# A change to a kernel

A Trainium2 kernel in Tile. Each change is traced through the code before it is run; then its result is given, and at the end why.

## The inputs

From the reference program:

~~~python
D_MODEL = 1024
BATCH = 1
SEQ = 512
DEPTH = 1
ML_HEADS = 4
ML_HEAD_DIM = 128
ML_WIDTH = ML_HEADS * ML_HEAD_DIM
ML_CHUNK = 128
CONV_WIDTH = 4
ATT_Q_HEADS = 8
ATT_KV_HEADS = 2
ATT_HEAD_DIM = 64
ATT_WIDTH = ATT_Q_HEADS * ATT_HEAD_DIM
ATT_KV_WIDTH = ATT_KV_HEADS * ATT_HEAD_DIM
WINDOW = 128
ROPE_THETA = 10000.0
D_MIX = ML_WIDTH + ATT_WIDTH
COL_SIZES = (2 * ML_WIDTH, ML_WIDTH, ML_WIDTH, ML_HEADS, ML_HEADS, ATT_WIDTH, ATT_KV_WIDTH, ATT_KV_WIDTH)
SPLIT_POINTS = tuple(sum(COL_SIZES[:i + 1]) for i in range(len(COL_SIZES) - 1))
D_IN_PROJ = sum(COL_SIZES)
N_GROUPS = 4
EXPERTS_PER_GROUP = 8
N_EXPERTS = N_GROUPS * EXPERTS_PER_GROUP
TOP_K_INNER = 2
D_EXPERT = 256
LN_EPS = 1e-5
ALPHA = (2.0 * DEPTH) ** 0.25
BETA = (8.0 * DEPTH) ** -0.25
kernel_name = "hymba_mlstm_swa_hiermoe_deepnorm"
~~~

The reference program's inputs, by name, type and shape:

~~~text
x: float32 [1, 512, 1024]
w_in: float32 [1, 1024, 2824]
conv_w: float32 [1, 4, 1024]
conv_b: float32 [1, 1024]
mlstm_gate_bias: float32 [1, 2, 4]
mlstm_norm_w: float32 [1, 512]
attn_sinks: float32 [1, 8]
w_out: float32 [1, 1024, 1024]
ln1_w: float32 [1, 1024]
ln1_b: float32 [1, 1024]
w_group_router: float32 [1, 1024, 4]
b_group_router: float32 [1, 4]
w_expert_router: float32 [1, 1024, 32]
b_expert_router: float32 [1, 32]
w_exp_gate: float32 [1, 32, 1024, 256]
w_exp_up: float32 [1, 32, 1024, 256]
w_exp_down: float32 [1, 32, 256, 1024]
ln2_w: float32 [1, 1024]
ln2_b: float32 [1, 1024]
~~~

## The kernel

This version passes the check below. Parts that the changes do not touch are left out, as marked.

~~~python
from itertools import chain
import numpy as np
import concourse.bass as bass
import concourse.tile as tile
from concourse import mybir
from concourse._compat import with_exitstack
from concourse.masks import make_identity
F32 = mybir.dt.float32
F32R = mybir.dt.float32r
BF16 = mybir.dt.bfloat16
F16 = mybir.dt.float16
I32 = mybir.dt.int32
U32 = mybir.dt.uint32
AF = mybir.ActivationFunctionType
OP = mybir.AluOpType
AX = mybir.AxisListType
ENG = mybir.EngineType
T = 512
DM = 1024
NCH = 4
P = 128
DIN = 2824
NE = 32
DE = 256
CAP = 64
NBLK = 48
ALPHA = 2.0 ** 0.25
EPS = 1e-5
BIG = 200000.0
SLOT = 1056
N0, NM, NR, NX = 12, 18, 10, 0
XPAIRS = 1
NV = 2
def ap_of(src, offset, dims):
    return bass.AP(tensor=src.tensor, offset=src.offset + offset, ap=dims)
@with_exitstack
def layer_kernel(ctx, tc, x, w_in, conv_w, conv_b, gate_bias, norm_w, sinks, w_out, ln1_w, ln1_b,
                 w_gr, b_gr, w_er, b_er, w_gate, w_up, w_down, ln2_w, ln2_b, cos_t, sin_t, out,
                 dbg=None):
    nc = tc.nc
    V, A, G, TE, SP = nc.vector, nc.scalar, nc.gpsimd, nc.tensor, nc.sync
    C = ctx.enter_context(tc.tile_pool(name="consts", bufs=1))
    W = ctx.enter_context(tc.tile_pool(name="small", bufs=2))
    PS = ctx.enter_context(tc.tile_pool(name="psum", bufs=1, space=bass.MemoryType.PSUM))
    DR = ctx.enter_context(tc.tile_pool(name="dram", bufs=1, space=bass.MemoryType.DRAM))
    ctx.enter_context(tc.manual_schedule(engines={ENG.SP}))
    pools = {}
    def open_pool(key, n, size, side):
        cm = tc.tile_pool(name=key, bufs=n, side=side, reuse_waits="tile")
        pools[key] = (cm, cm.__enter__(), size)
    def close_pool(key):
        pools.pop(key)[0].__exit__(None, None, None)
    def slot(name, dt=F32, pool="mix"):
        _, p_, n = pools[pool]
        return p_.tile([P, n], dt, tag="s", name=name)
    free = []
    def open_ring(key, n, side):
        open_pool(key, n, DM, side)
        free.extend([key] * n)
    def rslot(name):
        key = free.pop(0)
        return slot(name, pool=key)[:, :DM], key
    open_ring("ring0", N0, "left")
    open_pool("mix", NM, SLOT, "left")
    open_pool("wr", NR, SLOT, "left")
    open_pool("xt", 8, DM, "right")
    def bank(name, n=512, tag="m"):
        return PS.tile([P, n], F32, tag=tag, name=name, bufs={"m": 4, "t": 2, "pj": 2}[tag])
    def show(name, ap):
        if dbg is not None and name in dbg:
            SP.dma_start(dbg[name], ap)
    x2 = x.rearrange("b s d -> (b s) d")
    o2 = out.rearrange("b s d -> (b s) d")
    win = w_in[0]
    yd = DR.tile([2 * T, DM], F32, name="yd")
    COLS = [(2048, 264), (2312, 256), (2568, 256)] + [(256 * i, 256) for i in range(8)]
    raws = {}
    def load_w(i):
        c0, n = COLS[i]
        r = []
        for h in range(2):
            t = slot("wraw", pool="wr")[:, :4 * n].rearrange("p (j n) -> p j n", j=4)
            SP.dma_start(t, ap_of(win, h * 512 * DIN + c0, [[DIN, P], [P * DIN, 4], [1, n]]))
            r.append(t)
        raws[i] = r
    xc = []
    for c in range(NCH):
        t = slot("xc")[:, :DM]
        SP.dma_start(t, x2[c * P:(c + 1) * P])
        xc.append(t)
        if c == 0:
            load_w(0)
    ident = C.tile([P, P], F32, name="ident")
    make_identity(nc, ident)
    def bload(t, src, n):
        G.dma_start(t, ap_of(src, 0, [[0, P], [1, n]]))
        return t
    gbias = bload(C.tile([P, 8], F32, name="gbias"), gate_bias, 8)
    def par(*steps):
        steps = list(steps)
        while steps:
            for g in list(steps):
                if next(g, True):
                    steps.remove(g)
    def split(hi, lo, src, eng=V):
        A.activation(hi, src, AF.Copy)
        eng.tensor_tensor(lo, src, hi, op=OP.subtract)
    def mm3(o, lh, ll, rh, rl, start, stop):
        TE.matmul(o, lh, rh, start=start, stop=False)
        TE.matmul(o, ll, rh, start=False, stop=False)
        TE.matmul(o, lh, rl, start=False, stop=stop)
    def rsqrt(o, v, n):
        G.tensor_scalar(o, v, EPS, None, op0=OP.add)
        G.tensor_tensor(o, o, mhalf[:, 0:n], op=OP.pow)
    def ln_apply(xin, st, w, b, xo):
        mv = W.tile([P, 2], F32, name="lnmv")
        V.bn_aggr(mv, st)
        rs = W.tile([P, 1], F32, name="lnrs")
        rsqrt(rs, mv[:, 1:2], 1)
        for h in range(2):
            hs = slice(h * 512, (h + 1) * 512)
            V.scalar_tensor_tensor(xin[:, hs], xin[:, hs], mv[:, 0:1], w[:, hs], op0=OP.subtract,
                                   op1=OP.mult)
            V.scalar_tensor_tensor(xo[:, hs], xin[:, hs], rs, b[:, hs], op0=OP.mult, op1=OP.add)
    xh = [slot("xh", F32R, "xt").rearrange("p (j n) -> p j n", j=2) for _ in range(4)]
    xl = [slot("xl", F32R, "xt").rearrange("p (j n) -> p j n", j=2) for _ in range(4)]
    def x_t(c):
        for g in range(2):
            p_ = bank("xt", tag="t").rearrange("p (j n) -> p j n", j=4)
            for j in range(4):
                k = g * 4 + j
                TE.transpose(p_[:, j], xc[c][:, k * P:(k + 1) * P], ident)
            for h in range(2):
                q = g * 2 + h
                split(xh[q][:, :, c * P:(c + 1) * P], xl[q][:, :, c * P:(c + 1) * P],
                      p_[:, 2 * h:2 * h + 2])
    ws = {}
    def split_w(i):
        raw = raws.pop(i)
        n = COLS[i][1]
        r = []
        for h in range(2):
            hi = slot("wh", F32R, "wr")[:, :4 * n].rearrange("p (j n) -> p j n", j=4)
            lo = slot("wl", F32R, "wr")[:, :4 * n].rearrange("p (j n) -> p j n", j=4)
            split(hi, lo, raw[h])
            r.append((hi, lo))
        ws[i] = r
    def xs_mm(o, i, c):
        for j in range(8):
            hi, lo = ws[i][j // 4]
            cs = slice(c * P, (c + 1) * P)
            mm3(o, xh[j // 2][:, j % 2, cs], xl[j // 2][:, j % 2, cs], hi[:, j % 4], lo[:, j % 4],
                j == 0, j == 7)
    tq = {}
# ... lines 155 to 157 left out
    gates = C.tile([P, NCH, 8], F32, name="gates")
    def unit_att(i, c):
# ... lines 160 to 167 left out
        elif i == 1:
            A.copy(tq[c][:, off:off + n], p_[:, :n])
        else:
            A.copy(tq[c][:, off:648], p_[:, :648 - off])
            A.copy(av[:, c], p_[:, 648 - off:n])
    qk = [slot("qk")[:, :DM].rearrange("p (j n) -> p j n", j=2) for _ in range(4)]
    def qk_of(m):
        return qk[m // 2][:, m % 2]
    def unit_qk(m):
        i, half = 3 + m // 2, m % 2
# ... lines 178 to 191 left out
        V.scalar_tensor_tensor(qk_of(m), th, 1.0, acc, op0=OP.add, op1=OP.mult)
# ... lines 193 to 196 left out
    def unit_v(i, h):
        hf = i - 7
        p_ = bank("pj", tag="pj").rearrange("p (c n) -> p c n", c=2)
        for a in range(2):
            xs_mm(p_[:, a], i, 2 * h + a)
        A.copy(va[h][:, :, 2 * hf:2 * hf + 2, 0:128], p_.rearrange("p c (h d) -> p c h d", h=2))
    def unit_o(i, h):
        hf = i - 9
        hs = slice(hf * 256, (hf + 1) * 256)
        p_ = bank("pj", tag="pj").rearrange("p (c n) -> p c n", c=2)
        for a in range(2):
            xs_mm(p_[:, a], i, 2 * h + a)
        A.activation(og[h][:, :, hs], p_, AF.Tanh, scale=0.5)
        V.scalar_tensor_tensor(og[h][:, :, hs], og[h][:, :, hs], 1.0,
                               nw[:, None, hs].to_broadcast([P, 2, 256]), op0=OP.add, op1=OP.mult)
# ... lines 212 to 222 left out
        cs = cosd[:, c].rearrange("p (t d) -> p t d", t=2)
# ... lines 224 to 236 left out
    def att_t(c):
        s = rq[c]
        p_ = bank("qt", tag="t").rearrange("p (j n) -> p j n", j=4)
        for j in range(4):
            TE.transpose(p_[:, j], s[:, j * P:(j + 1) * P], ident)
        A.copy(attT[c // 2][:, c % 2], p_)
        p2 = bank("kt", tag="t").rearrange("p (j n) -> p j n", j=4)
        for v in range(2):
            TE.transpose(p2[:, v], s[:, 512 + v * P:512 + (v + 1) * P], ident)
        A.copy(kT[:, :, c * P:(c + 1) * P], p2[:, 0:2])
    def att_s(c, v):
        if v == 0:
            pr[c] = slot("pr")[:, :DM].rearrange("p (h n) -> p h n", h=8)
            den[c] = W.tile([P, 5, 8], F32, name="den")
# ... lines 251 to 282 left out
    def att_p(c, v):
        p_ = bank("pt", tag="t").rearrange("p (h n) -> p h n", h=4)
        for h in range(4):
            TE.transpose(p_[:, h], pr[c][:, 4 * v + h], ident)
        t = slot("pT")[:, :DM].rearrange("p (t h n) -> p t h n", t=2, h=4)
        pT[c, v] = t
        V.tensor_mul(t[:, 1], p_, triu[:, None].to_broadcast([P, 4, P]))
        if c:
            V.tensor_mul(t[:, 0], p_, kprev[:, None].to_broadcast([P, 4, P]))
    def att_o(c):
        p_ = bank("av")
        for t in ((0, 1) if c else (1,)):
            for v in range(2):
                TE.matmul(p_[64 * v:64 * v + 64], av[:, c - 1 + t, 64 * v:64 * v + 64],
                          pT[c, v][:, t].rearrange("p h n -> p (h n)"),
                          start=(t == 0 or c == 0), stop=(t == 1))
        A.copy(attT[c // 2][:, c % 2], p_.rearrange("p (g n) -> p g n", g=4))
# ... lines 300 to 305 left out
    mcol = C.tile([P, 4], F32, name="mcol")
    tok = C.tile([P, 4, NCH, 4], F32, name="tok")
    dec = C.tile([P, NCH, 4], F32, name="dec")
    V.memset(mcol, 0.0)
    def gates_lf():
        f = gates[:, :, 4:8]
        u = W.tile([P, NCH, 4], F32, name="glf")
        V.scalar_tensor_tensor(u, f, -1.0, f, op0=OP.mult, op1=OP.min)
        A.activation(u, u, AF.Exp)
        A.activation(u, u, AF.Ln, bias=1.0)
        V.scalar_tensor_tensor(lfp[:, :, 0:4], f, 0.0, u, op0=OP.min, op1=OP.subtract)
        V.tensor_copy(ip[:, :, 0:4], gates[:, :, 0:4])
    def gates_rows():
        l2 = lfp.rearrange("p c h -> p (c h)")
        p_ = bank("gr", tag="t")
        TE.matmul(p_[:, 0:P], l2, triu, start=True, stop=True)
        TE.matmul(p_[:, P:2 * P], ip.rearrange("p c h -> p (c h)"), ident, start=True, stop=False)
        TE.matmul(p_[:, P:2 * P], l2, ntriu, start=False, stop=True)
        ab, ta = row[0], row[1]
        V.tensor_copy(ab, p_[:, 0:P])
        V.tensor_copy(ta, p_[:, P:2 * P])
        cm = row[2]
        V.tensor_tensor_scan(cm, ta, ta, -3e38, op0=OP.max, op1=OP.max)
        for c in range(NCH - 1):
            r = slice(32 * c, 32 * c + 4)
            V.scalar_tensor_tensor(mcol[32 * c + 32:32 * c + 36, 0:1], cm[r, P - 1:P], mcol[r, 0:1],
                                   ab[r, P - 1:P], op0=OP.max, op1=OP.add)
        V.tensor_scalar(cm, cm, mcol[:, 0:1], None, op0=OP.max)
        V.tensor_scalar(mcol[:, 1:2], cm[:, P - 1:P], -1.0, None, op0=OP.mult)
        V.tensor_tensor(ab, ab, cm, op=OP.add)
        A.activation(row[3], cm, AF.Exp, bias=mcol[:, 0:1], scale=-1.0)
        A.activation(row[4], ab, AF.Exp, scale=-1.0)
        A.activation(row[5], ta, AF.Exp, bias=mcol[:, 1:2])
        A.activation(mcol[:, 2:3], mcol[:, 0:1], AF.Exp, bias=mcol[:, 1:2])
        V.tensor_scalar(cm, cm, -1.0, None, op0=OP.mult)
    def gates_tok():
        p_ = bank("gt", tag="t").rearrange("p (q n) -> p q n", q=4)
        for q, r in enumerate((1, 3, 4, 5)):
            TE.transpose(p_[:, q], row[r], ident)
        V.tensor_copy(tok, p_.rearrange("p q (c h) -> p q c h", c=NCH)[:, :, :, 0:4])
        V.tensor_scalar(tok[:, 3], tok[:, 3], 0.25 * 128.0 ** -0.5, None, op0=OP.mult)
        p2 = bank("gd", tag="t")
        TE.matmul(p2[:, 0:P], mcol[:, 2:3].to_broadcast([P, P]), ident, start=True, stop=True)
        V.tensor_copy(dec, p2[:, 0:P].rearrange("p (c h) -> p c h", c=NCH)[:, :, 0:4])
    st = {}
    hml = {}
    def ml_w(c):
        p_ = bank("mw").rearrange("p (h n) -> p h n", h=4)
        TE.matmul(p_, identb, negm[:, None].to_broadcast([P, 4, P]), start=True, stop=False)
        for h in range(4):
            r = 32 * c + h
            TE.matmul(p_[:, h], ident[:, r:r + 1].to_broadcast([P, P]), row[2], start=False, stop=h == 3)
        st[c] = slot("st")[:, :DM].rearrange("p (t h n) -> p t h n", t=2, h=4)
        for h in range(4):
            A.activation(st[c][:, 0, h], p_[:, h], AF.Exp, bias=tok[:, 0, c, h:h + 1])
    def ml_s(c):
        p_ = bank("ms").rearrange("p (h n) -> p h n", h=4)
        cs = slice(c * P, (c + 1) * P)
        for h in range(4):
            TE.matmul(p_[:, h], qk_of(4 + h)[:, cs], qk_of(h)[:, cs], start=True, stop=True)
        V.scalar_tensor_tensor(st[c][:, 0], p_, 0.25 * 128.0 ** -0.5, st[c][:, 0], op0=OP.mult,
                               op1=OP.mult)
        if c < NCH - 1:
            p2 = bank("mk", tag="t").rearrange("p (h n) -> p h n", h=4)
            for h in range(4):
                TE.transpose(p2[:, h], qk_of(4 + h)[:, cs], ident)
            for h in range(4):
                A.activation(st[c][:, 1, h], p2[:, h], AF.Copy, scale=tok[:, 3, c, h:h + 1])
    def ml_n(c):
        cs = slice(c * P, (c + 1) * P)
        vc = va[c // 2][:, c % 2]
        if c % 2 == 0:
# ... lines 378 to 380 left out
        sm = W.tile([P, 4, 4], F32, name="mls")
        for g in range(2):
            pi = bank("ni")[:, 0:258].rearrange("p (h d) -> p h d", h=2)
            for a in range(2):
                h = 2 * g + a
                TE.matmul(pi[:, a], st[c][:, 0, h], vc[:, h], start=True, stop=True)
            if c:
                pc = bank("nc")[:, 0:258].rearrange("p (h d) -> p h d", h=2)
                for a in range(2):
                    h = 2 * g + a
                    TE.matmul(pc[:, a], qk_of(h)[:, cs], cst[:, h], start=True, stop=True)
                for a in range(2):
                    h = 2 * g + a
                    A.activation(num[:, h], pc[:, a], AF.Copy, scale=tok[:, 1, c, h:h + 1])
                V.tensor_add(num[:, 2 * g:2 * g + 2], num[:, 2 * g:2 * g + 2], pi)
            else:
                A.copy(num[:, 2 * g:2 * g + 2], pi)
        V.scalar_tensor_tensor(sm[:, 0], num[:, :, 128], -1.0, num[:, :, 128], op0=OP.mult, op1=OP.max)
        V.tensor_max(sm[:, 0], sm[:, 0], tok[:, 2, c])
        V.reciprocal(sm[:, 0], sm[:, 0])
        V.tensor_mul(hc, num[:, :, 0:128], sm[:, 0, :, None].to_broadcast([P, 4, P]))
        bs = W.tile([P, 4, 6], F32, name="mlb")
        mv = W.tile([P, 4, 2], F32, name="mlmv")
        for h in range(4):
            V.bn_stats(bs[:, h], hc[:, h])
            V.bn_aggr(mv[:, h], bs[:, h])
        rsqrt(sm[:, 1], mv[:, :, 1], 4)
        for h in range(4):
            V.tensor_scalar(hc[:, h], hc[:, h], mv[:, h, 0:1], sm[:, 1, h:h + 1], op0=OP.subtract,
                            op1=OP.mult)
    def ml_g(c):
        hc = hml[c // 2][:, c % 2].rearrange("p h d -> p (h d)")
        V.tensor_mul(hc, hc, og[c // 2][:, c % 2])
    def ml_c(c):
        vc = va[c // 2][:, c % 2]
        for g in range(2):
            pu = bank("nu")[:, 0:258].rearrange("p (h d) -> p h d", h=2)
            for a in range(2):
                h = 2 * g + a
                TE.matmul(pu[:, a], st[c][:, 1, h], vc[:, h], start=True, stop=True)
            for a in range(2):
                h = 2 * g + a
                if c:
                    V.scalar_tensor_tensor(cst[:, h], cst[:, h], dec[:, c, h:h + 1], pu[:, a],
                                           op0=OP.mult, op1=OP.add)
                else:
                    V.tensor_copy(cst[:, h], pu[:, a])
    def load_part(e, i):
        src = (w_gate, w_up, w_down)[i // 2][0]
        a = src[e] if isinstance(e, int) else src[bass.ds(e, 1)].rearrange("o k n -> (o k) n")
        t, key = rslot("we")
        keys.append(key)
        if i >= 4:
            SP.dma_start(t, a.rearrange("(p j) n -> p j n", p=P)[:, i - 4])
        else:
            t = t.rearrange("p (j n) -> p j n", j=4)
            SP.dma_start(t, a.rearrange("(p j) n -> p j n", p=P)[:, 4 * (i % 2):4 * (i % 2) + 4])
        return t
    keys = []
    def release(p, down):
        free.extend(keys[12 * p + 8:12 * p + 12] if down else keys[12 * p:12 * p + 8])
    loads = [(p, i, b) for p in range(16) for i in range(6) for b in range(2)]
    pairs = {p: ([], []) for p in range(16)}
    def prefetch(n):
        while loads and n > 0:
            p, i, b = loads.pop(0)
            pairs[p][b].append(load_part(2 * p + b, i))
            n -= 1
    def load_pair(es):
        r = ([], [])
        for i in range(6):
            for b in range(2):
                r[b].append(load_part(es[b], i))
        return r
    def need(i):
        if i not in raws:
            load_w(i)
        split_w(i)
    with tc.manual_schedule(engines={ENG.PE, ENG.DVE, ENG.Activation}):
        x_t(0)
        need(0)
        x_t(1)
        for c in range(NCH):
            unit_att(0, c)
            if c < 2:
                x_t(c + 2)
    identb = C.tile([P, P], BF16, name="identb")
    G.tensor_copy(identb, ident)
    onesb = C.tile([P, P], BF16, name="onesb")
    G.memset(onesb, 1.0)
    def tri(name, mult, op, dt=F32, val=1.0, fill=0.0):
        t = C.tile([P, P], F32, name=name) if dt == F32 else W.tile([P, P], F32, name="trif", bufs=1)
        G.memset(t, val)
        G.affine_select(t, t, pattern=[[mult, P]], compare_op=op, fill=fill, base=0,
                        channel_multiplier=-mult)
        if dt == F32:
            return t
        u = C.tile([P, P], dt, name=name)
        G.tensor_copy(u, t)
        return u
    sink = bload(C.tile([P, 8], F32, name="sink"), sinks, 8)
    csn = slot("csn")
# ... lines 483 to 486 left out
    cw = C.tile([P, 4, 8], F32, name="cw")
    for j in range(4):
        G.dma_start(cw[:, j], ap_of(conv_w, j * DM, [[1, P], [P, 8]]))
    cb = C.tile([P, 8], F32, name="cb")
    G.dma_start(cb, ap_of(conv_b, 0, [[1, P], [P, 8]]))
    triu = tri("triu", 1, OP.is_ge)
    ktri = tri("ktri", -1, OP.is_ge, I32)
    negm = tri("negm", 1, OP.is_ge, BF16, val=0.0, fill=-1e30)
    stril = tri("stril", 1, OP.is_gt, BF16)
    ntriu = C.tile([P, P], F32, name="ntriu")
    G.tensor_scalar(ntriu, triu, -1.0, None, op0=OP.mult)
    kprev = C.tile([P, P], F32, name="kprev")
    G.tensor_scalar(kprev, triu, -1.0, 1.0, op0=OP.mult, op1=OP.add)
    nw = bload(csn[:, 512:1024], norm_w, 512)
    G.tensor_scalar(nw, nw, 0.5, None, op0=OP.mult)
    rw = C.tile([P, 8, 36], F32, name="rw")
    G.dma_start(rw[:, :, 0:4], ap_of(w_gr, 0, [[4, P], [4 * P, 8], [1, 4]]))
    G.dma_start(rw[:, :, 4:36], ap_of(w_er, 0, [[32, P], [32 * P, 8], [1, 32]]))
    rb = C.tile([P, 36], F32, name="rb")
    G.dma_start(rb[:, 0:4], ap_of(b_gr, 0, [[0, P], [1, 4]]))
    G.dma_start(rb[:, 4:36], ap_of(b_er, 0, [[0, P], [1, 32]]))
    mhalf = C.tile([P, 4], F32, name="mhalf")
    G.memset(mhalf, -0.5)
    iot = C.tile([P, 2 * P], F32, name="iot")
    G.iota(iot, pattern=[[1, 2 * P]], base=0, channel_multiplier=0, allow_small_or_imprecise_dtypes=True)
    iot64 = C.tile([P, 7], F32, name="iot64")
    G.iota(iot64, pattern=[[64, 7]], base=64, channel_multiplier=0, allow_small_or_imprecise_dtypes=True)
    destc = C.tile([P, NCH, 2], F32, name="destc")
    G.iota(destc, pattern=[[P, NCH], [T, 2]], base=1, channel_multiplier=1,
           allow_small_or_imprecise_dtypes=True)
    for i in (1, 2):
        need(i)
# ... lines 519 to 542 left out
    units += [(i, unit_o, (i, h)) for i in (9, 10) for h in range(2)]
    for u, (i, f, a) in enumerate(units):
        if i not in ws:
            need(i)
# ... lines 547 to 553 left out
    def load_wo(kt):
        t = slot("wo", pool="wr")[:, :DM]
        if kt < 4:
            SP.dma_start(t, wo[kt * P:(kt + 1) * P])
        else:
            for v in range(2):
                SP.dma_start(t[64 * v:64 * v + 64], ap_of(wo, (512 + v * 256 + (kt - 4) * 64) * DM,
                                                          [[DM, 64], [1, DM]]))
        pool = "wr" if kt >= 4 else "wo"
        hi = slot("woh", F32R, pool)[:, :DM]
        lo = slot("wol", F32R, pool)[:, :DM]
        split(hi, lo, t, V if kt >= 4 else G)
        wos[kt] = (hi, lo)
    x1, x1h, x1l, amh, mlm, pys = [], [], [], {}, {}, {}
    def pair_of(d, c, name):
        if c // 2 not in d:
            d[c // 2] = [slot(name, F32R)[:, :DM].rearrange("p (c k n) -> p c k n", c=2, k=4)
                         for _ in range(2)]
        return [t[:, c % 2] for t in d[c // 2]]
    def att_split(c):
        hi, lo = pair_of(amh, c, "ams")
        split(hi, lo, attT[c // 2][:, c % 2])
    def ml_split(c):
        p_ = bank("mt", tag="t").rearrange("p (h n) -> p h n", h=4)
        for h in range(4):
            TE.transpose(p_[:, h], hml[c // 2][:, c % 2, h], ident)
        hi, lo = pair_of(mlm, c, "mls")
        split(hi, lo, p_)
    def out_mm(c, att, halves=(0, 1)):
        hi, lo = pair_of(amh if att else mlm, c, "")
        if att:
            pys[c] = [bank("py", tag="pj" if c == 2 else "m") for _ in range(2)]
        for h in halves:
            hs = slice(h * 512, (h + 1) * 512)
            for k in range(4):
                wh, wl = wos[4 * att + k]
                mm3(pys[c][h], hi[:, k], lo[:, k], wh[:, hs], wl[:, hs], bool(att) and k == 0,
                    not att and k == 3)
    def vec(name, src, t=None):
        t = slot(name)[:, :DM] if t is None else t
        SP.dma_start(t, ap_of(src, 0, [[0, P], [1, DM]]))
        return t
    ohs = C.tile([P, NCH, NE], BF16, name="ohs")
    rsc = slot("rsc")
    oh = rsc[:, 768:1024].rearrange("p (c k e) -> p c k e", c=NCH, k=2)
    rank = C.tile([P, NCH, 2], F32, name="rank")
    idf = C.tile([P, NCH, 2], F32, name="idf")
    cola = C.tile([P, NCH, 2], F32, name="cola")
    cwt = C.tile([P, NCH, 2], F32, name="cwt")
    gl8s = [C.tile([P, 8], F32, name=f"gl8{i}") for i in range(NCH)]
# ... lines 604 to 606 left out
    def norm_a(c, halves=(0, 1)):
        xc_ = x1[c]
        if c not in n1:
            n1[c] = (W.tile([P, 2, 6], F32, name="lnst"), W.tile([P, 4], F32, name="lnmv"))
        s6, mv = n1[c]
        for h in halves:
            hs = slice(h * 512, (h + 1) * 512)
            V.scalar_tensor_tensor(xc_[:, hs], xc_[:, hs], ALPHA, pys[c][h], op0=OP.mult, op1=OP.add)
            V.bn_stats(s6[:, h], xc_[:, hs])
        if 1 in halves:
            V.bn_aggr(mv[:, 0:2], s6)
            rsqrt(mv[:, 2:3], mv[:, 1:2], 1)
# ... lines 619 to 637 left out
    def x1_split(c):
        v = x1[c].rearrange("p (q j) -> p j q", j=8)
        x1h.append(slot("x1h", F32R)[:, :DM].rearrange("p (j q) -> p j q", j=8))
        x1l.append(slot("x1l", F32R)[:, :DM].rearrange("p (j q) -> p j q", j=8))
        split(x1h[c], x1l[c], v, G)
    xts = {}
    def route_t(c):
        xt = slot("x1T")[:, :DM].rearrange("p (j n) -> p j n", j=8)
        xts[c] = xt
        for g in range(2):
            p_ = bank("rt", tag="t").rearrange("p (j n) -> p j n", j=4)
            for j in range(4):
                k = 4 * g + j
                TE.transpose(p_[:, j], x1[c][:, k * P:(k + 1) * P], ident)
            A.copy(xt[:, 4 * g:4 * g + 4], p_)
    pls = {}
    def route_m(c):
        pls[c] = bank("lg")
        for j in range(8):
            TE.matmul(pls[c][:, 0:36], xts[c][:, j], rw[:, j], start=j == 0, stop=j == 7)
    rds = {}
    def route_d(c):
        lg = W.tile([P, 36], F32, name="lg", bufs=4)
# ... lines 661 to 665 left out
        gm = W.tile([P, 8], F32, name="gm", bufs=4)
        gi = W.tile([P, 8], U32, name="gi")
# ... lines 668 to 671 left out
        r = W.tile([P, 12], F32, name="rr", bufs=4)
        V.tensor_copy(r[:, 3:4], gi[:, 0:1])
        yield
        og_ = W.tile([P, 4], F32, name="ohg")
# ... lines 676 to 680 left out
        ev = W.tile([P, 8], F32, name="ev", bufs=4)
        ix = W.tile([P, 8], U32, name="ix")
# ... lines 683 to 687 left out
        yield
        V.tensor_tensor(oh[:, c], iot[:, None, 0:NE].to_broadcast([P, 2, NE]),
                        idf[:, c, :, None].to_broadcast([P, 2, NE]), op=OP.is_equal)
        yield
        V.tensor_add(ohs[:, c], oh[:, c, 0], oh[:, c, 1])
        yield
        rds[c] = (r, gm, ev)
    def route_w(c):
# ... lines 696 to 698 left out
        ex = W.tile([P, 4], F32, name="rex")
# ... lines 700 to 704 left out
        yield
        V.tensor_scalar(r[:, 9:10], r[:, 8:9], 1.0, None, op0=OP.add)
        yield
        V.reciprocal(r[:, 9:10], r[:, 9:10])
# ... lines 709 to 715 left out
    def route_r(c):
        pk = bank("rk")
        TE.matmul(pk[:, 0:NE], stril, ohs[:, c], start=True, stop=c == 0)
        for b in range(c):
            TE.matmul(pk[:, 0:NE], onesb, ohs[:, b], start=False, stop=b == c - 1)
        t2 = W.tile([P, 2, NE], F32, name="rkt")
        V.tensor_mul(t2, oh[:, c], pk[:, None, 0:NE].to_broadcast([P, 2, NE]))
        yield
        V.tensor_reduce(rank[:, c], t2, axis=AX.X, op=OP.add)
        yield
        V.scalar_tensor_tensor(cola[:, c], idf[:, c], float(CAP), rank[:, c], op0=OP.mult, op1=OP.add)
        yield
        u = W.tile([P, 2], F32, name="over")
# ... lines 729 to 731 left out
        yield
    def hot_tiles():
        return (slot("oh")[:, :DM].rearrange("p (c s) -> p c s", c=NCH),
                slot("ohr", F32R)[:, :DM].rearrange("p (c s) -> p c s", c=NCH))
    def hot(ts, c, col):
        V.tensor_scalar(ts[0][:, c], iot, col[:, 0:1], None, op0=OP.is_equal)
        yield
        V.scalar_tensor_tensor(ts[1][:, c], iot, col[:, 1:2], ts[0][:, c], op0=OP.is_equal, op1=OP.add)
        yield
    def pick(p_, j2, o, c, g, n=2):
        for s, w in enumerate((x1h, x1l)):
            TE.matmul(p_[:, j2, 0:P * n], w[c][:, 2 * g + j2], o[:, c, 0:P * n], start=c == 0 and s == 0 and j2 == 0,
                      stop=c == NCH - 1 and s == 1 and j2 == 1)
    def pick_out(xs, p_, g, n=2):
        d = xs[g // 2][:, 2 * (g % 2):2 * (g % 2) + 2, 0:P * n]
        if g % 2:
            V.tensor_copy(d, p_[:, :, 0:P * n])
        else:
            A.copy(d, p_[:, :, 0:P * n])
    def xs_tiles():
        return [slot("xs")[:, :DM].rearrange("p (j n) -> p j n", j=4) for _ in range(2)]
    def hots(p):
        ts, steps = hots_of(p)
        par(steps)
        return ts[1]
    def hots_of(p):
        ts = hot_tiles()
        def steps():
            t = W.tile([P, 8], F32, name="pcol")
            V.tensor_scalar(t, cola.rearrange("p c k -> p (c k)") if p < 16 else q[:, 6], -float(P * p),
                            None, op0=OP.add)
            yield
            for c in range(NCH):
                yield from hot(ts, c, t[:, 2 * c:2 * c + 2])
        return ts, steps()
    def pairs_x(o, n):
        xs = xs_tiles()
        for g in range(4):
            p_ = bank("xp", tag="t").rearrange("p (j n) -> p j n", j=2)
            for j in range(2):
                for c in range(NCH):
                    pick(p_, j, o, c, g, n)
            pick_out(xs, p_, g, n)
        return xs
    oh0 = None
    def first_hot(c):
        nonlocal oh0
        if c == 0:
            oh0 = hot_tiles()
        return hot(oh0, c, cola[:, c])
    xp0 = []
    def first_pick(c):
        if c == 0:
            xp0.extend(bank("xp", tag=t).rearrange("p (j n) -> p j n", j=2) for t in ("pj", "pj", "m", "m"))
        for g in range(4):
            for j in range(2):
                pick(xp0[g], j, oh0[1], c, g)
    NP = 16 + XPAIRS
    def pair_gu(xs, b, wa, wb):
        pg = bank("pg")
        for u in range(2):
            for j in range(8):
                for ab, w in enumerate((wa, wb)):
                    TE.matmul(pg[64 * ab:64 * ab + 64, 256 * u:256 * u + 256],
                              xs[j // 4][:, j % 4, P * b + 64 * ab:P * b + 64 * ab + 64], w[2 * u + j // 4][:, j % 4],
                              start=j == 0, stop=j == 7)
        return pg
    def pair_h(pg):
        h = slot("hid")[:, 0:DE]
        A.activation(h, pg[:, 0:256], AF.Silu)
        V.tensor_mul(h, h, pg[:, 256:512])
        return h
    def dn_mm(h, wa, wb):
        ph = bank("ph", tag="t")[:, 0:256].rearrange("p (j n) -> p j n", j=2)
        hv = h.rearrange("p (q j) -> p j q", j=2)
        for j in range(2):
            TE.transpose(ph[:, j], hv[:, j], ident)
        ht = slot("ht")[:, 0:256].rearrange("p (j n) -> p j n", j=2)
        V.tensor_copy(ht, ph)
        py = [bank("yo"), bank("yo")]
        for u in range(2):
            for j in range(2):
                for ab, w in enumerate((wa, wb)):
                    TE.matmul(py[u][64 * ab:64 * ab + 64], ht[:, j, 64 * ab:64 * ab + 64],
                              w[4 + j][:, 512 * u:512 * u + 512], start=j == 0, stop=j == 1)
        return py
    def put(ys, si):
        G.indirect_dma_start(out=yd[:, :], out_offset=bass.IndirectOffsetOnAxis(ap=si, axis=0),
                             in_=ys, in_offset=None, bounds_check=2 * T - 1, oob_is_err=False)
    def pair_dn(h, wa, wb, si, cs):
        py = dn_mm(h, wa, wb)
        ys = slot("ys")[:, :DM]
        A.activation(ys[:, 0:512], py[0], AF.Copy, scale=cs)
        V.tensor_scalar(ys[:, 512:1024], py[1], cs, None, op0=OP.mult)
        put(ys, si)
    q = C.tile([P, 7, 8], F32, name="slq")
    rk8 = rank.rearrange("p c k -> p (c k)")
    id8 = idf.rearrange("p c k -> p (c k)")
    idxs = C.tile([P, NBLK // 2], I32, name="idxs")
    eid = C.tile([1, 16], I32, name="eid")
    nxp = C.tile([1, 1], I32, name="nxp")
    xcn = C.tile([NE, 10], F32, name="xcn")
    xi = C.tile([P, NE], F32, name="xi")
    xb = C.tile([P, NE], F32, name="xb")
    tv = C.tile([P, 2, NBLK // 2], F32, name="tv")
    cws = C.tile([P, NBLK // 2], F32, name="cws")
    tabs = []
    def slots_a():
        pn = bank("cnt")
        for c in range(NCH):
            TE.matmul(pn[0:NE, 0:1], ohs[:, c], onesb[:, 0:1], start=c == 0, stop=c == NCH - 1)
        V.tensor_copy(xcn[:, 8:9], pn[0:NE, 0:1])
        yield
        V.tensor_scalar(xcn[:, 0:7], iot64[0:NE], xcn[:, 8:9], None, op0=OP.is_lt)
        yield
        V.tensor_reduce(xcn[:, 9:10], xcn[:, 0:7], axis=AX.X, op=OP.add)
        yield
    def slots_b():
        ohr = slot("ohrk")[:, 0:512].rearrange("p (a e) -> p a e", a=8)
        ohb = slot("ohbk")[:, 0:768].rearrange("p (a t e) -> p a t e", a=8, t=2)
        c8 = cwt.rearrange("p c k -> p (c k)")
        tabs.extend((ohr, ohb))
        px = bank("xcum")
        xcb = xcn[:, 9:10].to_broadcast([NE, P])
        TE.matmul(px[:, 0:NE], xcb, triu[0:NE, 0:NE], start=True, stop=True)
        V.tensor_copy(xi, px[:, 0:NE])
        yield
        TE.matmul(px[:, 64:64 + NE], xcb, ident[0:NE, 0:NE], start=True, stop=True)
        V.tensor_sub(xb, xi, px[:, 64:64 + NE])
        yield
        o8 = oh.rearrange("p c k e -> p (c k) e")
        tmp = rsc[:, 0:256].rearrange("p (a e) -> p a e", a=8)
        V.tensor_mul(tmp, o8, xb[:, None].to_broadcast([P, 8, NE]))
        yield
        V.tensor_reduce(q[:, 0], tmp, axis=AX.X, op=OP.add)
        yield
        V.tensor_tensor(tmp[:, :, 0:7], rk8[:, :, None].to_broadcast([P, 8, 7]),
                        iot64[:, None].to_broadcast([P, 8, 7]), op=OP.is_ge)
        yield
        V.tensor_reduce(q[:, 1], tmp[:, :, 0:7], axis=AX.X, op=OP.add)
        yield
        V.scalar_tensor_tensor(q[:, 2], q[:, 1], -64.0, rk8, op0=OP.mult, op1=OP.add)
        yield
        V.scalar_tensor_tensor(q[:, 3], q[:, 1], 31.0, q[:, 0], op0=OP.add, op1=OP.add)
        yield
        V.tensor_sub(q[:, 3], q[:, 3], id8)
# ... lines 878 to 883 left out
        yield
        V.scalar_tensor_tensor(q[:, 6], q[:, 3], float(CAP), q[:, 2], op0=OP.mult, op1=OP.add)
        yield
        V.tensor_tensor(ohr, iot[:, None, 0:CAP].to_broadcast([P, 8, CAP]),
# ... lines 888 to 890 left out
        for i in range(8):
            for t, w in enumerate((d8, c8)):
                V.tensor_scalar(ohb[:, i, t], iot[:, 0:NBLK], q[:, 3, i:i + 1], w[:, i:i + 1],
                                op0=OP.is_equal, op1=OP.mult)
                yield
    def slots_c():
# ... lines 897 to 902 left out
        for h in range(2):
            V.tensor_copy(tv[64 * h:64 * h + 64, 0], pv[:, 0, h])
            V.tensor_copy(cws[64 * h:64 * h + 64], pv[:, 1, h])
        V.tensor_scalar(tv[:, 1], tv[:, 0], 0.0, BIG, op0=OP.is_equal, op1=OP.mult)
        V.scalar_tensor_tensor(tv[:, 1], tv[:, 0], -1.0, tv[:, 1], op0=OP.add, op1=OP.add)
        V.tensor_copy(idxs, tv[:, 1])
        ecm = rsc[0:1, 256:768].rearrange("p (a e) -> p a e", a=16)
        V.tensor_tensor(ecm, xi[0:1, None].to_broadcast([1, 16, NE]),
                        iot[0:1, 0:16, None].to_broadcast([1, 16, NE]), op=OP.is_le)
        ef = C.tile([1, 20], F32, name="ef")
        V.tensor_reduce(ef[:, 0:16], ecm, axis=AX.X, op=OP.add)
        V.tensor_scalar(eid, ef[:, 0:16], float(NE - 1), None, op0=OP.min)
        V.tensor_scalar(ef[:, 16:17], xi[0:1, NE - 1:NE], 0.5, 0.25, op0=OP.mult, op1=OP.add)
        V.tensor_copy(nxp, ef[:, 16:17])
    close_pool("xt")
    open_pool("wo", 8, DM, "right")
# ... lines 919 to 925 left out
    for c in range(NCH):
        x1.append(slot("x1")[:, :DM])
        G.tensor_copy(x1[c][:, 0:1], attT[1][:, 1, 0, 0:1])
        SP.dma_start(x1[c], x2[c * P:(c + 1) * P])
    l1w, l1b = vec("l1w", ln1_w), vec("l1b", ln1_b)
    free.extend(["mix"] * NX)
# ... lines 932 to 941 left out
    norm_a(0)
    par(norm_b(0))
    out_mm(1, 0)
    ml_split(3)
    out_mm(3, 1)
    norm_a(1)
    par(norm_b(1))
    close_pool("wr")
    open_ring("ring1", NR, "left")
    prefetch(NR)
    xs = xs_tiles()
    with tc.manual_schedule(engines={ENG.PE, ENG.DVE, ENG.Pool}):
        route_t(0)
        out_mm(2, 0)
        route_m(0)
        x1_split(0)
        norm_a(2)
        par(norm_b(2), route_d(0))
        route_t(1)
        out_mm(3, 0, (0,))
        x1_split(1)
        route_m(1)
        norm_a(3, (0,))
        par(route_d(1), chain(route_r(0), first_hot(0)))
        out_mm(3, 0, (1,))
        norm_a(3, (1,))
        route_t(2)
        route_m(2)
        par(norm_b(3))
        x1_split(2)
        first_pick(0)
        route_t(3)
        par(route_d(2), chain(route_r(1), first_hot(1)))
        route_m(3)
        x1_split(3)
        par(route_r(2))
        par(route_d(3), first_hot(2))
        first_pick(1)
        first_pick(2)
        par(route_r(3))
        par(first_hot(3))
        first_pick(3)
        for g in range(4):
            pick_out(xs, xp0[g], g)
        par(slots_a())
        pg = pair_gu(xs, 0, *pairs[0])
        hn, steps = hots_of(2)
        hn = hn[1]
        par(slots_b(), *[route_w(c) for c in range(NCH)], steps)
        hs01 = [pair_h(pg)]
        hs01.append(pair_h(pair_gu(xs, 1, *pairs[1])))
        slots_c()
    close_pool("wo")
    open_ring("ring2", 8, "right")
    prefetch(8)
    for n, t in (("idxs", idxs), ("eid", eid), ("cwt", cwt), ("idf", idf), ("rank", rank)):
        show(n, t)
    zt = slot("zt")[:, :DM]
    G.memset(zt, 0.0)
    put(zt, idxs[:, 16:17])
    tok16 = C.tile([P, 4], F32, name="tok16")
    V.tensor_scalar(tok16[:, 0:1], tv[:, 0, 16:17], T + 0.5, -float(T), op0=OP.is_gt, op1=OP.mult)
    V.scalar_tensor_tensor(tok16[:, 0:1], tv[:, 0, 16:17], -1.0, tok16[:, 0:1], op0=OP.add, op1=OP.add)
    V.tensor_scalar(tok16[:, 1:2], tok16[:, 0:1], -2.0 * P, None, op0=OP.add)
    nx = nc.values_load(nxp[0:1, 0:1], min_val=0, max_val=8)
    prev = None
    for p in range(16):
        release(p, False)
        if p:
            release(p - 1, True)
        if p + 2 < 16:
            while loads and free:
                prefetch(1)
        elif p == 14:
            pairs[16] = load_pair([SP.value_load(eid[0:1, k:k + 1], min_val=0, max_val=NE - 1)
                                   for k in range(2)])
        wa, wb = pairs.pop(p)
        h = hs01[p] if p < 2 else pair_h(pair_gu(xs, p % 2, wa, wb))
        if p % 2:
            xs = pairs_x(hn, min(2, NP - p - 1))
            if p + 3 < NP:
                hn = hots(p + 3)
        if prev:
            pair_dn(*prev)
        prev = (h, wa, wb, idxs[:, p:p + 1], cws[:, p:p + 1])
    pair_dn(*prev)
    release(15, False)
    release(15, True)
    def dyn_hot():
        ts = hot_tiles()
        for c in range(NCH):
            par(hot(ts, c, dcol[:, 2 * c:2 * c + 2]))
        return ts[1]
    def dyn_pair(it):
        ig = W.tile([P, 1], I32, name="dig")
        V.tensor_copy(ig, idxs[:, bass.ds(it + 16, 1)])
        cs = W.tile([P, 1], F32, name="dcs")
        V.tensor_copy(cs, cws[:, bass.ds(it + 16, 1)])
        V.tensor_scalar(dcol, dcol, -float(P), None, op0=OP.add)
        ws2 = load_pair([SP.value_load(eid[0:1, bass.ds(it * 2 + i, 1)], min_val=0, max_val=NE - 1)
                         for i in range(2)])
        pair_dn(pair_h(pair_gu(pairs_x(dyn_hot(), 1), 0, *ws2)), *ws2, ig, cs)
    dcol = C.tile([P, 8], F32, name="dcol")
    V.tensor_scalar(dcol, q[:, 6], -float(P * (NP - 1)), None, op0=OP.add)
    with tc.For_i(XPAIRS, nx, 1) as it:
        dyn_pair(it)
    release(17, False)
    release(17, True)
    ya = [[rslot("ya")[0] for _ in range(2)] for _ in range(NCH)]
    for c in range(NCH):
        for k in range(2):
            SP.dma_start(ya[c][k], yd[k * T + c * P:k * T + (c + 1) * P])
        if c == 0:
            l2w, l2b = vec("l2w", ln2_w, rslot("l2w")[0]), vec("l2b", ln2_b, rslot("l2b")[0])
    wa, wb = pairs.pop(16)
    py = dn_mm(pair_h(pair_gu(xs, 0, wa, wb)), wa, wb)
    oh2 = slot("oh2", F32R)[:, 0:T]
    for i in range(2):
        V.tensor_scalar(oh2[:, 256 * i:256 * i + 256], iot, tok16[:, i:i + 1], None, op0=OP.is_equal)
    yh, yl = slot("yh", F32R)[:, :DM], slot("yl", F32R)[:, :DM]
    for u in range(2):
        us = slice(512 * u, 512 * u + 512)
        A.activation(yh[:, us], py[u], AF.Copy, scale=cws[:, 16:17])
        V.scalar_tensor_tensor(yl[:, us], py[u], cws[:, 16:17], yh[:, us], op0=OP.mult, op1=OP.subtract)
    xa = []
    for c in range(NCH):
        z = slot("xa")[:, :DM]
        xa.append(z)
        v = z.rearrange("p (q j) -> p j q", j=8)
        G.tensor_add(v, x1h[c].bitcast(F32), x1l[c].bitcast(F32))
        for h in range(2):
            hs = slice(h * 512, (h + 1) * 512)
            p_ = bank("zc")
            for s, t in enumerate((yh, yl)):
                TE.matmul(p_, oh2[:, c * P:(c + 1) * P], t[:, hs], start=s == 0, stop=s == 1)
            V.scalar_tensor_tensor(z[:, hs], z[:, hs], ALPHA, p_, op0=OP.mult, op1=OP.add)
    for c in range(NCH):
        z = xa[c]
        s6 = W.tile([P, 2, 6], F32, name="lnst")
        for k in range(2):
            for h in range(2):
                hs = slice(h * 512, (h + 1) * 512)
                V.tensor_add(z[:, hs], z[:, hs], ya[c][k][:, hs])
                if k:
                    V.bn_stats(s6[:, h], z[:, hs])
        mv = W.tile([P, 4], F32, name="lnmv")
        V.bn_aggr(mv[:, 0:2], s6)
        rsqrt(mv[:, 2:3], mv[:, 1:2], 1)
        V.tensor_scalar(mv[:, 3:4], mv[:, 2:3], mv[:, 0:1], -1.0, op0=OP.mult, op1=OP.mult)
        for h in range(2):
# ... lines 1092 to 1094 left out
            G.tensor_add(z[:, hs], z[:, hs], l2b[:, hs])
        SP.dma_start(o2[c * P:(c + 1) * P], z)
    close_pool("ring2")
    close_pool("ring1")
    close_pool("mix")
    close_pool("ring0")
_INS = ["x", "w_in", "conv_w", "conv_b", "mlstm_gate_bias", "mlstm_norm_w", "attn_sinks", "w_out",
        "ln1_w", "ln1_b", "w_group_router", "b_group_router", "w_expert_router", "b_expert_router",
        "w_exp_gate", "w_exp_up", "w_exp_down", "ln2_w", "ln2_b"]
def rope_tables():
    half = 32
    inv = (np.float32(10000.0) ** (-np.arange(half, dtype=np.float32) / np.float32(half))).astype(np.float32)
    ang = np.arange(T, dtype=np.float32)[:, None] * inv[None, :]
    c, s = np.cos(ang).astype(np.float32), np.sin(ang).astype(np.float32)
    return (np.ascontiguousarray(np.concatenate([c, c], 1)),
            np.ascontiguousarray(np.concatenate([-s, s], 1)))
def kernel(**inputs):
    import concourse.bacc as bacc
    from concourse.bass_utils import run_bass_kernel_spmd
    nc = bacc.Bacc("TRN2", target_bir_lowering=False, num_devices=1)
    arrays, args = {}, []
    named = [(n, np.ascontiguousarray(inputs[n])) for n in _INS]
    named += list(zip(("rope_cos", "rope_sin"), rope_tables()))
    for name, a in named:
        arrays[f"in_{name}"] = a
        args.append(nc.dram_tensor(f"in_{name}", a.shape, mybir.dt.from_np(a.dtype),
                                   kind="ExternalInput").ap())
    args.append(nc.dram_tensor("out_0", (1, T, DM), F32, kind="ExternalOutput").ap())
    with tile.TileContext(nc) as tc:
        layer_kernel(tc, *args)
    r = run_bass_kernel_spmd(nc, [arrays], core_ids=[0])
    return r.results[0]["out_0"]
~~~

## The check

Each version is built for the chip and then run in the instruction-level simulator with its race detector on. The run must end, and the outputs must be finite and agree with the reference within bounds. A version can fail by a data race, a semaphore race, a deadlock, NaN or inf, wrong values, a read of memory that it has not written, or a refusal by the build. The simulator fills memory that was never written with NaN and refuses most reads of bytes that still belong to an earlier tile. Tile gives a tile its slot at its first write; tiles of one tag take their slots in the order in which the code first writes them, while other ready work may be reordered; a deadlock over slots is found when the kernel is built.

## Change 1, to the kernel above

~~~diff
--- before.py
+++ after.py
@@ -31,6 +31,7 @@
 N0, NM, NR, NX = 12, 18, 10, 0
 XPAIRS = 1
 NV = 2
+LP = 2
 def ap_of(src, offset, dims):
     return bass.AP(tensor=src.tensor, offset=src.offset + offset, ap=dims)
 @with_exitstack
@@ -425,16 +426,17 @@
                                            op0=OP.mult, op1=OP.add)
                 else:
                     V.tensor_copy(cst[:, h], pu[:, a])
-    def load_part(e, i):
+    def part(e, i):
         src = (w_gate, w_up, w_down)[i // 2][0]
         a = src[e] if isinstance(e, int) else src[bass.ds(e, 1)].rearrange("o k n -> (o k) n")
+        a = a.rearrange("(p j) n -> p j n", p=P)
+        return a[:, i - 4] if i >= 4 else a[:, 4 * (i % 2):4 * (i % 2) + 4]
+    def load_part(e, i):
         t, key = rslot("we")
         keys.append(key)
-        if i >= 4:
-            SP.dma_start(t, a.rearrange("(p j) n -> p j n", p=P)[:, i - 4])
-        else:
+        if i < 4:
             t = t.rearrange("p (j n) -> p j n", j=4)
-            SP.dma_start(t, a.rearrange("(p j) n -> p j n", p=P)[:, 4 * (i % 2):4 * (i % 2) + 4])
+        SP.dma_start(t, part(e, i))
         return t
     keys = []
     def release(p, down):
@@ -1003,7 +1005,44 @@
     V.tensor_scalar(tok16[:, 0:1], tv[:, 0, 16:17], T + 0.5, -float(T), op0=OP.is_gt, op1=OP.mult)
     V.scalar_tensor_tensor(tok16[:, 0:1], tv[:, 0, 16:17], -1.0, tok16[:, 0:1], op0=OP.add, op1=OP.add)
     V.tensor_scalar(tok16[:, 1:2], tok16[:, 0:1], -2.0 * P, None, op0=OP.add)
-    nx = nc.values_load(nxp[0:1, 0:1], min_val=0, max_val=8)
+    def dyn_hot():
+        ts = hot_tiles()
+        for c in range(NCH):
+            par(hot(ts, c, dcol[:, 2 * c:2 * c + 2]))
+        return ts[1]
+    def dyn_gu(xs, es):
+        pg = bank("pg")
+        for u in range(2):
+            for ab in range(2):
+                for g in range(2):
+                    w = slot("wd")[:, :DM].rearrange("p (j n) -> p j n", j=4)
+                    SP.dma_start(w, part(es[ab], 2 * u + g))
+                    for j in range(4):
+                        TE.matmul(pg[64 * ab:64 * ab + 64, 256 * u:256 * u + 256],
+                                  xs[g][:, j, 64 * ab:64 * ab + 64], w[:, j], start=g + j == 0,
+                                  stop=g + j == 4)
+        return pg
+    def dyn_pair(it):
+        ig = W.tile([P, 1], I32, name="dig")
+        V.tensor_copy(ig, idxs[:, bass.ds(it + 16, 1)])
+        cs = W.tile([P, 1], F32, name="dcs")
+        V.tensor_copy(cs, cws[:, bass.ds(it + 16, 1)])
+        V.tensor_scalar(dcol, dcol, -float(P), None, op0=OP.add)
+        es = [SP.value_load(eid[0:1, bass.ds(it * 2 + i, 1)], min_val=0, max_val=NE - 1)
+              for i in range(2)]
+        h = pair_h(dyn_gu(pairs_x(dyn_hot(), 1), es))
+        wd = [[None] * 6 for _ in range(2)]
+        for j in range(2):
+            for ab in range(2):
+                wd[ab][4 + j] = slot("wd")[:, :DM]
+                SP.dma_start(wd[ab][4 + j], part(es[ab], 4 + j))
+        pair_dn(h, *wd, ig, cs)
+    dcol = C.tile([P, 8], F32, name="dcol")
+    def dyn_loop():
+        V.tensor_scalar(dcol, q[:, 6], -float(P * (NP - 1)), None, op0=OP.add)
+        nx = nc.values_load(nxp[0:1, 0:1], min_val=0, max_val=8)
+        with tc.For_i(XPAIRS, nx, 1) as it:
+            dyn_pair(it)
     prev = None
     for p in range(16):
         release(p, False)
@@ -1024,29 +1063,11 @@
         if prev:
             pair_dn(*prev)
         prev = (h, wa, wb, idxs[:, p:p + 1], cws[:, p:p + 1])
+        if p == LP:
+            dyn_loop()
     pair_dn(*prev)
     release(15, False)
     release(15, True)
-    def dyn_hot():
-        ts = hot_tiles()
-        for c in range(NCH):
-            par(hot(ts, c, dcol[:, 2 * c:2 * c + 2]))
-        return ts[1]
-    def dyn_pair(it):
-        ig = W.tile([P, 1], I32, name="dig")
-        V.tensor_copy(ig, idxs[:, bass.ds(it + 16, 1)])
-        cs = W.tile([P, 1], F32, name="dcs")
-        V.tensor_copy(cs, cws[:, bass.ds(it + 16, 1)])
-        V.tensor_scalar(dcol, dcol, -float(P), None, op0=OP.add)
-        ws2 = load_pair([SP.value_load(eid[0:1, bass.ds(it * 2 + i, 1)], min_val=0, max_val=NE - 1)
-                         for i in range(2)])
-        pair_dn(pair_h(pair_gu(pairs_x(dyn_hot(), 1), 0, *ws2)), *ws2, ig, cs)
-    dcol = C.tile([P, 8], F32, name="dcol")
-    V.tensor_scalar(dcol, q[:, 6], -float(P * (NP - 1)), None, op0=OP.add)
-    with tc.For_i(XPAIRS, nx, 1) as it:
-        dyn_pair(it)
-    release(17, False)
-    release(17, True)
     ya = [[rslot("ya")[0] for _ in range(2)] for _ in range(NCH)]
     for c in range(NCH):
         for k in range(2):
~~~

### Trace

1. Diff, hunk by hunk.
 - `LP = 2` is a new constant.
 - `part(e, i)` takes the source address out of `load_part`; `load_part` keeps `rslot`, `keys` and one `SP.dma_start`.
 - `dyn_hot` moves above the main loop. `dyn_gu` is new: eight "wd" tiles of pool "mix", tag "s", and one PSUM bank "pg". `dyn_pair` no longer calls `load_pair`; it loads four more "wd" tiles for the down weights. The `V.tensor_scalar` that first sets `dcol` and `values_load` move into `dyn_loop`.
 - `if p == LP: dyn_loop()` runs the dynamic loop after pair 2's trip.
 - The old loop after pair 15 and `release(17, ...)` are removed.

2. Is `part` the same address? With `i < 4`, `a` is [128, 8, 256] and the slice takes 4 rows of j, shape [128, 4, 256], matching the rearranged `t`. With `i >= 4`, 256 rows become [128, 2, 1024] and `a[:, i - 4]` is [128, 1024]. Both agree with the two removed DMA lines.

3. Does `dyn_gu` pick the right weights? `part(es[ab], 2 * u + g)` has `i // 2 = u` (gate, then up) and `i % 2 = g` (j 0–3, then 4–7). `xs[g][:, j, ...]` is the old `xs[j // 4][:, j % 4, ...]` with b = 0. `pairs_x(..., 1)` writes columns 0:128 and the reads take 0:64 and 64:128, so every byte read has been written.

4. Are the start and stop flags right? `start=g + j == 0` holds only at (0,0). `stop=g + j == 4` with j at most 3 holds only at (1,3), the last matmul. Each accumulation runs its eight matmuls together, in the order u, ab, g, j. A start clears the whole bank on the quadrants written, as the Trainium skill's PSUM page states. For ab = 0 these are quadrants 0–1, for ab = 1 quadrants 2–3. When u = 1 starts on columns 256:512, the u = 0 sum of those quadrants is complete; clearing bits leaves its data. No partial sum is lost.

5. Loop values: `dcol` starts at q6 − 128·16 and the first trip subtracts 128, giving pair 17 at it = 1. `idxs[:, it + 16]` is column 17 and `eid[it * 2 + i]` is 2 and 3. The last possible trip, it = 7, reads column 23 of 24 and eid 14, 15 of 16. `q`, `idxs`, `cws`, `eid`, `nxp` are all written by `slots_b`/`slots_c` or before, ahead of the main loop. `slots_b` and `slots_c` are partly left out, but the printed writes of `q[:, 6]`, `idxs`, `cws`, `eid` and `nxp` stand there.

6. Mix slots at the loop's entry, of 18. Pair 1's trip set `xs = pairs_x(hn, 2)` for pairs 2 and 3 and `hn = hots(4)`. After pair 2's trip, still needed: x1h 4, x1l 4, xs 2, hn 1, and h of pair 2 in `prev`, 1. That is 12, leaving 6. Can the body run in six?
 - First writes run oh, ohr, xs0, xs1, wd, wd; the third wd takes oh's slot, free once the hot steps end. Later wd tiles take slots of ohr and of earlier wd tiles, whose matmuls need only xs and their own DMA.
 - Then hid (xs and the gate/up wd free), four down wd tiles, ht: 12 + 1 + 4 + 1 = 18 even with hid still counted.
 - ys needs a nineteenth only while hid is held; the two transposes that end hid precede ht's write, so its slot returns. ys fits, and no wd release depends on ys.
 The order of first writes therefore closes without a cycle.

7. Can an SP prefetch before the loop wait for something after it? At p = 2 the code calls `release(2, False)` and `release(1, True)` and then prefetches. The readers of those slots are `pair_gu` of pair 2 and `pair_dn` of pair 1. Both are written in the same trip, above `dyn_loop()`. `release(2, True)` comes at p = 3, after the loop, so no load before the loop waits on pair 2's pending `pair_dn`. So no load queued before the loop can hold its barrier on work that stands after the loop.

8. Ring accounting without the old loop: 30 ring slots. Pair 16's `load_pair` at p = 14 still takes keys 192–203. Formerly the dynamic body took 204–215 and `release(17)` gave them back; neither remains, so indices stay in step. After `release(15, True)`, 30 − 12 = 18 are free and ya, l2w, l2b take 10.

9. Tiles alive over the loop include ring tiles of coming pairs, xs, hn and hid. Their DMAs may be in flight at entry; the tracked writers remain those in the code, and later readers wait on them. Before the change xs of pair 16 and its weights crossed the same loop, so the kind of crossing is the same, though more loads are outstanding. Generated semaphores are not written by hand anywhere in the diff.

10. DRAM: `put` in the loop scatters to `yd` rows picked by `ig`; the later puts of pairs 3–15 have their own rows, and the ya reads of `yd` follow all of them in code and are tracked. `put(zt, idxs[:, 16:17])` is still earlier than the loop.

11. PSUM tags: "m" gives pg and two yo of four; "t" gives xp and ph of two. No bank read after the loop is opened before it; `prev` holds SBUF only.

12. Operands: wd is an fp32 SBUF tile of 4096 bytes inside a 4224-byte slot; matmul sees fp32 by fp32 as in `pair_gu`. `pair_dn(h, *wd, ig, cs)` gets two six-element lists and reads only indices 4 and 5, which are filled. SP holds two index values over twelve DMAs, as `load_pair` also did. `dcol` is bound before `dyn_loop` is called.

13. Weighing: no fault follows from the printed lines. The riskiest new demand is the mix pool inside the loop, 12 held plus up to 6; it closes because hid's transposes precede `V.tensor_copy(ht, ph)` and give ys a slot. Remaining doubt lies in the loop standing among outstanding prefetches. The forecast is a pass.

Verdict before the run: it passes the check (chance of passing: 78 in 100).

### Result

The version deadlocked.

~~~text
DeadlockException: Deadlock detected!
Tile pcol_4116 (needed by I-4117, InstTensorScalarPtr from kernel.py::763) is waiting for a slot of tag 'pcol' (without tag= or offset=, a tile's tag is its name) of pool 'small' (bufs=2); all of that tag's slots are held by pcol_3620, pcol_3868.
Tile oh_3319 (needed by I-3284, BassTileLoopBlock from kernel.py::1044) is waiting for a slot of tag 's' of pool 'mix' (bufs=18); only 12 of that tag's slots are held (by hid_3245, ohr_3156, x1h_2485, x1h_2546, x1h_2638, x1h_2715, x1l_2486, x1l_2547, x1l_2639, x1l_2716, xs_3081, xs_3082), but this control-flow block can't start until as many are free as its body uses.
If the tiles on a line above must be live at the same time, raise bufs= for their tag or give some of them another tag.
  line 1144, in kernel: with tile.TileContext(nc) as tc:
~~~

## Trying a fix

The loop block of line 1044, I-3284, must find as many "mix" slots free as its body uses. Of bufs=18, 12 are held: eight x1h/x1l, xs_3081, xs_3082, ohr_3156 and hid_3245, so six are free. The body writes 19 tiles of tag "s": oh, ohr, two xs, hid, ht, ys and twelve wd. Step 6 of the trace assumed slots could turn over after entry. The twelve `slot("wd")` tiles and the pending `prev` set the fault off. The held hid needs `pair_dn`, which stands after the loop and itself needs mix slots behind oh_3319; the pcol line follows from later hots stuck there. A repair must take wd out of mix and free a seventh slot for the other seven tiles. Four of ring2's eight slots serve wd without added SBUF, then return to the ring.

~~~diff
--- before.py
+++ after.py
@@ -995,6 +995,7 @@
         slots_c()
     close_pool("wo")
-    open_ring("ring2", 8, "right")
-    prefetch(8)
+    open_ring("ring2", 4, "right")
+    open_pool("wd", 4, DM, "right")
+    prefetch(4)
     for n, t in (("idxs", idxs), ("eid", eid), ("cwt", cwt), ("idf", idf), ("rank", rank)):
         show(n, t)
@@ -1016,5 +1017,5 @@
             for ab in range(2):
                 for g in range(2):
-                    w = slot("wd")[:, :DM].rearrange("p (j n) -> p j n", j=4)
+                    w = slot("wd", pool="wd")[:, :DM].rearrange("p (j n) -> p j n", j=4)
                     SP.dma_start(w, part(es[ab], 2 * u + g))
                     for j in range(4):
@@ -1035,5 +1036,5 @@
         for j in range(2):
             for ab in range(2):
-                wd[ab][4 + j] = slot("wd")[:, :DM]
+                wd[ab][4 + j] = slot("wd", pool="wd")[:, :DM]
                 SP.dma_start(wd[ab][4 + j], part(es[ab], 4 + j))
         pair_dn(h, *wd, ig, cs)
@@ -1065,5 +1066,8 @@
         prev = (h, wa, wb, idxs[:, p:p + 1], cws[:, p:p + 1])
         if p == LP:
+            pair_dn(*prev)
+            prev = None
             dyn_loop()
+            free.extend(["wd"] * 4)
     pair_dn(*prev)
     release(15, False)
@@ -1116,4 +1120,5 @@
             G.tensor_add(z[:, hs], z[:, hs], l2b[:, hs])
         SP.dma_start(o2[c * P:(c + 1) * P], z)
+    close_pool("wd")
     close_pool("ring2")
     close_pool("ring1")
~~~

Finishing pair 2 first leaves 11 mix tiles and seven free slots, matching all seven mix tiles in the body. Pool wd is empty at entry; its four slots hold the four down tiles. Loads reach 34, 46 and 58 in trips 0 to 2, enough for each pair, and with the four slots returned all 192 are issued by trip 13. SBUF size is unchanged. The risk is a second fault from prefetches outstanding across the loop, or stricter block accounting. Chance of passing: 80 in 100.

The patched version passed the check.

The run confirms that wd in its own pool and `pair_dn` before the loop together remove the deadlock; neither was tested alone, and the patched version was not run on a chip. The patch cures the fault for the check. It gives up four prefetched parts before the loop and pair 2's deferred `pair_dn`. "A repair must take wd out of mix and free a seventh slot" is too strong: loading several weight parts in turn into one mix tile could also lower the demand, and no run shows that seven slots are the least that the other tiles need. Nor is the block's demand the plain count of the tiles that its body writes, as the comparison with 19 suggests: in the patched version the body writes twelve tiles of pool wd, which has four slots, and the block still starts. Slots do turn over inside the body; what step 6 of the trace left out is the condition for entering it.

## Why change 1 failed

The deciding rule is in the message: the block "can't start until as many are free as its body uses". The figure that Tile computes for mix is not printed, but it exceeds the six that were free. In the original kernel the body first-wrote only seven mix tiles, with its weights in the rings, and ran after pair 15, when ten were held and eight were free.

On a chip. The build stops while the instructions are being ordered, so no program exists and nothing reaches a chip.

The trace in hindsight. Step 6 went wrong. It counted the held and the free slots correctly, then walked the body slot by slot: "the third wd takes oh's slot, free once the hot steps end". That assumes that the block may start as soon as its first tiles have slots; it was never asked whether a `tc.For_i` block must have its demand free before it starts. The growth of the body from seven mix tiles to 19 stood in the diff.

Step 9 noted that hid and hn cross the loop, yet called the crossing "the same" in kind because xs and pair 16's weights had crossed before. In mix the crossing grew from ten tiles to twelve. Step 13 named the right place and closed it with an order inside the body, which does not show that the block can start.

Step 10 has a slip that did not bear on the fault: in the failing version the puts that follow the loop are those of pairs 2–15, not 3–15, since pair 2's `pair_dn` is still pending in `prev`. In the patched version that put comes before the loop.

To carry over. When a dynamic loop is moved among other work, count per tag the tiles still needed after it and compare the free slots with the tiles that the body first-writes, since, as the message puts it, the block can't start until as many are free as its body uses. That demand is not simply the number of tiles written: twelve wd tiles went through a pool of four slots that was empty at entry. But reuse inside the body is no proof that the block can start beside held tiles; in this run a possible reuse from tile to tile inside the body did not let it enter with six.
